# Expert gather path on the Pool queue: small integer adds into a scratch tile between semaphore waits and the dynamic copies and indirect DMAs

A Trainium2 kernel in raw Bass, reviewed for correctness before it was run.

## The reference

~~~python
import jax, jax.numpy as jnp
from jax import lax
import numpy as np
D_MODEL = 1024
BATCH = 1
SEQ = 128
DEPTH = 1
DEC_BATCH = 1
DEC_SEQ = 512
PAST_LEN = 256
GRID_W = 64
D_CONV = 512
CONV_K = 31
D_MLSTM = 512
N_HEADS = 4
HEAD_DIM = D_MLSTM // N_HEADS
CHUNK = 64
N_GROUPS = 4
EXPERTS_PER_GROUP = 4
N_EXPERTS = N_GROUPS * EXPERTS_PER_GROUP
TOP_K_IN_GROUP = 2
D_EXPERT = 256
N_ADA = 6
EPS = 1e-6
N_IN = 2 * D_CONV + 4 * D_MLSTM + 4 * N_HEADS + 2 * D_MODEL
kernel_name = 'hybrid_conv_mlstm_hmoe_diffusion_step'
def _in_splits():
    s0 = D_CONV
    s1 = 2 * D_CONV
    s2 = s1 + D_MLSTM
    s3 = s2 + D_MLSTM
    s4 = s3 + D_MLSTM
    s5 = s4 + D_MLSTM
    s6 = s5 + 4 * N_HEADS
    s7 = s6 + D_MODEL
    return [s0, s1, s2, s3, s4, s5, s6, s7]
def rms_norm(x, g):
    x32 = x.astype(jnp.float32)
    y = x32 * lax.rsqrt(jnp.mean(x32 * x32, axis=-1, keepdims=True) + EPS)
    return (y * g.astype(jnp.float32)).astype(x.dtype)
def layer_norm(x, g, b):
    x32 = x.astype(jnp.float32)
    mu = jnp.mean(x32, axis=-1, keepdims=True)
    xc = x32 - mu
    y = xc * lax.rsqrt(jnp.mean(xc * xc, axis=-1, keepdims=True) + EPS)
    return (y * g.astype(jnp.float32) + b.astype(jnp.float32)).astype(x.dtype)
def depthwise_conv(u, w, b, grid_w):
    B, T, C = u.shape
    if grid_w is not None:
        rows = T // grid_w
        u = u.reshape(B * rows, grid_w, C)
    y = lax.conv_general_dilated(
        u, w[:, None, :].astype(u.dtype), window_strides=(1,),
        padding=[(CONV_K // 2, CONV_K // 2)],
        dimension_numbers=('NWC', 'WIO', 'NWC'), feature_group_count=C)
    return (y + b.astype(y.dtype)).reshape(B, T, C)
def mlstm_dir(q, k, v, i_pre, f_pre, C0, n0, m0):
    B, H, T, Dh = q.shape
    nc = T // CHUNK
    q = q.astype(jnp.float32) * (HEAD_DIM ** -0.5)
    k = k.astype(jnp.float32)
    v = v.astype(jnp.float32)
    li = i_pre.astype(jnp.float32)
    lf = jax.nn.log_sigmoid(f_pre.astype(jnp.float32))
    def chunks(a):
        return jnp.moveaxis(a.reshape(a.shape[:2] + (nc, CHUNK) + a.shape[3:]), 2, 0)
    causal = jnp.tril(jnp.ones((CHUNK, CHUNK), dtype=bool))
    def step(carry, xs):
        C, n, m = carry
        qc, kc, vc, ic, lfc = xs
        bcum = jnp.cumsum(lfc, axis=-1)
        dmat = bcum[..., :, None] - bcum[..., None, :] + ic[..., None, :]
        dmat = jnp.where(causal, dmat, -jnp.inf)
        m_inter = bcum + m[..., None]
        m_t = jnp.maximum(m_inter, jnp.max(dmat, axis=-1))
        w_intra = jnp.exp(dmat - m_t[..., None])
        w_inter = jnp.exp(m_inter - m_t)
        s = jnp.einsum('bhtd,bhsd->bhts', qc, kc) * w_intra
        num = jnp.einsum('bhts,bhsd->bhtd', s, vc) + w_inter[..., None] * jnp.einsum('bhtd,bhde->bhte', qc, C)
        den = jnp.sum(s, axis=-1) + w_inter * jnp.einsum('bhtd,bhd->bht', qc, n)
        h = num / jnp.maximum(jnp.abs(den), jnp.exp(-m_t))[..., None]
        b_last = bcum[..., -1]
        g = b_last[..., None] - bcum + ic
        m_new = jnp.maximum(b_last + m, jnp.max(g, axis=-1))
        wk = jnp.exp(g - m_new[..., None])
        decay = jnp.exp(b_last + m - m_new)
        C_new = decay[..., None, None] * C + jnp.einsum('bhs,bhsd,bhse->bhde', wk, kc, vc)
        n_new = decay[..., None] * n + jnp.einsum('bhs,bhsd->bhd', wk, kc)
        return (C_new, n_new, m_new), h
    init = (C0.astype(jnp.float32), n0.astype(jnp.float32), m0.astype(jnp.float32))
    (C, n, m), h = lax.scan(step, init, (chunks(q), chunks(k), chunks(v), chunks(li), chunks(lf)))
    h = jnp.moveaxis(h, 0, 2).reshape(B, H, T, Dh)
    return h, (C, n, m)
def bi_mlstm(q, k, v, ig, fg, C0, n0, m0):
    hf, (Cf, nf, mf) = mlstm_dir(q, k, v, ig[:, 0], fg[:, 0], C0[:, 0], n0[:, 0], m0[:, 0])
    flip = lambda a: jnp.flip(a, axis=2)
    hb, (Cb, nb, mb) = mlstm_dir(flip(q), flip(k), flip(v), flip(ig[:, 1]), flip(fg[:, 1]),
                                 C0[:, 1], n0[:, 1], m0[:, 1])
    h = hf + flip(hb)
    return h, (jnp.stack([Cf, Cb], axis=1), jnp.stack([nf, nb], axis=1), jnp.stack([mf, mb], axis=1))
def hier_moe(h, p):
    B, T, D = h.shape
    x = h.reshape(B * T, D)
    gl = (x @ p['w_rg']).astype(jnp.float32) + p['b_rg'].astype(jnp.float32)
    gp = jax.nn.softmax(gl, axis=-1)
    gp_sel, gsel = lax.top_k(gp, 1)
    el = (x @ p['w_re']).astype(jnp.float32) + p['b_re'].astype(jnp.float32)
    el = el.reshape(-1, N_GROUPS, EXPERTS_PER_GROUP)
    el_sel = jnp.take_along_axis(el, gsel[:, :, None], axis=1)[:, 0]
    ep = jax.nn.softmax(el_sel, axis=-1)
    topv, topi = lax.top_k(ep, TOP_K_IN_GROUP)
    topv = topv / jnp.sum(topv, axis=-1, keepdims=True)
    weights = gp_sel * topv
    idx = gsel * EXPERTS_PER_GROUP + topi
    combine = jnp.einsum('nk,nke->ne', weights, jax.nn.one_hot(idx, N_EXPERTS, dtype=jnp.float32))
    combine = combine.astype(h.dtype)
    g = jnp.einsum('nd,edf->nef', x, p['w_e_gate'])
    u = jnp.einsum('nd,edf->nef', x, p['w_e_up'])
    act = jax.nn.silu(g) * u * combine[:, :, None]
    out = jnp.einsum('nef,efd->nd', act, p['w_e_down'])
    return out.reshape(B, T, D)
def trunk_layer(x, mod, C0, n0, m0, grid_w, p):
    B, T, _ = x.shape
    shift1, scale1, gate1, shift2, scale2, gate2 = (mod[:, i, None, :] for i in range(N_ADA))
    h = rms_norm(x, p['norm1_g']) * (1 + scale1) + shift1
    z = h @ p['w_in'] + p['b_in']
    a, ga, q, k, v, o, g_if, g_ma, g_mb = jnp.split(z, _in_splits(), axis=-1)
    u = a * jax.nn.sigmoid(ga)
    u = depthwise_conv(u, p['w_dw'], p['b_dw'], grid_w)
    u = jax.nn.silu(layer_norm(u, p['conv_ln_g'], p['conv_ln_b']))
    br_a = u @ p['w_conv_out']
    to_heads = lambda t: t.reshape(B, T, N_HEADS, HEAD_DIM).transpose(0, 2, 1, 3)
    g_if = (g_if.reshape(B, T, 2, 2, N_HEADS) + p['b_gates']).transpose(0, 2, 3, 4, 1)
    hm, st = bi_mlstm(to_heads(q), to_heads(k), to_heads(v), g_if[:, :, 0], g_if[:, :, 1], C0, n0, m0)
    hm = hm * lax.rsqrt(jnp.mean(hm * hm, axis=-1, keepdims=True) + EPS)
    hm = hm.transpose(0, 2, 1, 3).reshape(B, T, D_MLSTM) * p['mlstm_hn_g'].astype(jnp.float32)
    hm = (jax.nn.sigmoid(o.astype(jnp.float32)) * hm).astype(x.dtype)
    br_b = hm @ p['w_mlstm_out']
    mixed = (jax.nn.sigmoid(g_ma) * br_a + jax.nn.sigmoid(g_mb) * br_b) @ p['w_o']
    x = x + gate1 * mixed
    h2 = rms_norm(x, p['norm2_g']) * (1 + scale2) + shift2
    x = x + gate2 * hier_moe(h2, p)
    return x, st
def setup_inputs(seed: int = 0) -> dict:
    key = jax.random.key(seed)
    ks = jax.random.split(key, 32)
    nrm = lambda k, shape, s: jax.random.normal(k, shape, jnp.float32) * s
    D = D_MODEL
    f_bias = jnp.linspace(3.0, 6.0, N_HEADS, dtype=jnp.float32)
    gate_sel = jnp.array([0.0, 1.0], jnp.float32)[None, None, :, None]
    b_gates = nrm(ks[12], (DEPTH, 2, 2, N_HEADS), 0.1) + gate_sel * f_bias
    return {
        'x_prompt': nrm(ks[0], (BATCH, SEQ, D), 1.0),
        'x_sample': nrm(ks[1], (DEC_BATCH, DEC_SEQ, D), 1.0),
        'state_C': nrm(ks[2], (DEC_BATCH, DEPTH, 2, N_HEADS, HEAD_DIM, HEAD_DIM), 0.3),
        'state_n': nrm(ks[3], (DEC_BATCH, DEPTH, 2, N_HEADS, HEAD_DIM), 0.3),
        'state_m': nrm(ks[4], (DEC_BATCH, DEPTH, 2, N_HEADS), 0.5),
        'c': nrm(ks[5], (DEC_BATCH, D), 1.0),
        'c_ctx': nrm(ks[6], (D,), 1.0),
        'norm1_g': 1.0 + nrm(ks[7], (DEPTH, D), 0.05),
        'w_ada': nrm(ks[8], (DEPTH, D, N_ADA * D), 0.5 * D ** -0.5),
        'b_ada': nrm(ks[9], (DEPTH, N_ADA * D), 0.02),
        'w_in': nrm(ks[10], (DEPTH, D, N_IN), D ** -0.5),
        'b_in': nrm(ks[11], (DEPTH, N_IN), 0.02),
        'b_gates': b_gates,
        'w_dw': nrm(ks[13], (DEPTH, CONV_K, D_CONV), CONV_K ** -0.5),
        'b_dw': nrm(ks[14], (DEPTH, D_CONV), 0.02),
        'conv_ln_g': 1.0 + nrm(ks[15], (DEPTH, D_CONV), 0.05),
        'conv_ln_b': nrm(ks[16], (DEPTH, D_CONV), 0.02),
        'w_conv_out': nrm(ks[17], (DEPTH, D_CONV, D), D_CONV ** -0.5),
        'mlstm_hn_g': 1.0 + nrm(ks[18], (DEPTH, D_MLSTM), 0.05),
        'w_mlstm_out': nrm(ks[19], (DEPTH, D_MLSTM, D), D_MLSTM ** -0.5),
        'w_o': nrm(ks[20], (DEPTH, D, D), D ** -0.5),
        'norm2_g': 1.0 + nrm(ks[21], (DEPTH, D), 0.05),
        'w_rg': nrm(ks[22], (DEPTH, D, N_GROUPS), D ** -0.5),
        'b_rg': nrm(ks[23], (DEPTH, N_GROUPS), 0.01),
        'w_re': nrm(ks[24], (DEPTH, D, N_EXPERTS), D ** -0.5),
        'b_re': nrm(ks[25], (DEPTH, N_EXPERTS), 0.01),
        'w_e_gate': nrm(ks[26], (DEPTH, N_EXPERTS, D, D_EXPERT), D ** -0.5),
        'w_e_up': nrm(ks[27], (DEPTH, N_EXPERTS, D, D_EXPERT), D ** -0.5),
        'w_e_down': nrm(ks[28], (DEPTH, N_EXPERTS, D_EXPERT, D), D_EXPERT ** -0.5),
        'norm_final_g': 1.0 + nrm(ks[29], (D,), 0.05),
    }
def reference(x_prompt, x_sample, state_C, state_n, state_m, c, c_ctx, norm1_g, w_ada, b_ada,
              w_in, b_in, b_gates, w_dw, b_dw, conv_ln_g, conv_ln_b, w_conv_out, mlstm_hn_g,
              w_mlstm_out, w_o, norm2_g, w_rg, b_rg, w_re, b_re, w_e_gate, w_e_up, w_e_down,
              norm_final_g):
    B = x_prompt.shape[0]
    zC = jnp.zeros((B, 2, N_HEADS, HEAD_DIM, HEAD_DIM), jnp.float32)
    zn = jnp.zeros((B, 2, N_HEADS, HEAD_DIM), jnp.float32)
    zm = jnp.zeros((B, 2, N_HEADS), jnp.float32)
    xp, xs = x_prompt, x_sample
    new_C, new_n, new_m = [], [], []
    for l in range(DEPTH):
        p = {
            'norm1_g': norm1_g[l], 'w_in': w_in[l], 'b_in': b_in[l], 'b_gates': b_gates[l],
            'w_dw': w_dw[l], 'b_dw': b_dw[l], 'conv_ln_g': conv_ln_g[l], 'conv_ln_b': conv_ln_b[l],
            'w_conv_out': w_conv_out[l], 'mlstm_hn_g': mlstm_hn_g[l], 'w_mlstm_out': w_mlstm_out[l],
            'w_o': w_o[l], 'norm2_g': norm2_g[l], 'w_rg': w_rg[l], 'b_rg': b_rg[l], 'w_re': w_re[l],
            'b_re': b_re[l], 'w_e_gate': w_e_gate[l], 'w_e_up': w_e_up[l], 'w_e_down': w_e_down[l],
        }
        mod_ctx = (jax.nn.silu(c_ctx)[None, :] @ w_ada[l] + b_ada[l]).reshape(1, N_ADA, D_MODEL)
        mod_lat = (jax.nn.silu(c) @ w_ada[l] + b_ada[l]).reshape(-1, N_ADA, D_MODEL)
        xp, (Cl, nl, ml) = trunk_layer(xp, mod_ctx, zC, zn, zm, None, p)
        new_C.append(Cl)
        new_n.append(nl)
        new_m.append(ml)
        xs, _ = trunk_layer(xs, mod_lat, state_C[:, l], state_n[:, l], state_m[:, l], GRID_W, p)
    new_state_C = jnp.stack(new_C, axis=1)
    new_state_n = jnp.stack(new_n, axis=1)
    new_state_m = jnp.stack(new_m, axis=1)
    y_prompt = rms_norm(xp, norm_final_g)
    y_sample = rms_norm(xs, norm_final_g)
    return (y_prompt, y_sample, new_state_C, new_state_n, new_state_m)
_drawn_inputs = setup_inputs
def setup_inputs(seed=0):
    import zlib
    import numpy as np
    out = dict(_drawn_inputs(seed))
    spreads = {}
    factors = {'state_C': 8.0,
     'state_n': 8.0,
     'state_m': 8.0,
     'b_dw': 8.0,
     'conv_ln_g': 6.649,
     'conv_ln_b': 7.014,
     'mlstm_hn_g': 8.0,
     'norm2_g': 2.88,
     'b_rg': 8.0,
     'b_re': 7.197}
    for name, (base, spread) in spreads.items():
        noise = np.random.default_rng([zlib.crc32(name.encode()), seed]).standard_normal(out[name].shape)
        drawn = base * np.exp(spread * noise) if base else spread * noise
        out[name] = __import__('jax').numpy.asarray(drawn.astype(out[name].dtype))
    for name, factor in factors.items():
        out[name] = (out[name] * factor).astype(out[name].dtype)
    return out
~~~

## The kernel before

This version passed the check below.

Parts that the change does not touch are left out, as marked.

~~~python
from contextlib import ExitStack
import concourse.bass as bass
from concourse import mybir
P = 128
D = 1024
KT = D // P
TP, TL = 128, 512
T = TP + TL
NT = T // P
HALF = T // 2
H, HD = 4, 128
DI = H * HD
CT = DI // P
CK = 31
PADW = CK // 2
GW = 64
ROWS = TL // GW
PITCH = GW + PADW
U0 = PADW
U1 = PADW + TP + PADW
UW = U1 + ROWS * PITCH
YW = UW - 2 * PADW
NE, GE, NG = 16, 4, 4
DE = 256
CAP = P
OVER = 9
NB = NE + OVER
NS = NB + NB % 2
CH = 2048
NRAW = 3
EPS = 1e-6
QS = HD ** -0.5
NEG = -1e30
F32, F32R, BF16, I32 = mybir.dt.float32, mybir.dt.float32r, mybir.dt.bfloat16, mybir.dt.int32
ALU = mybir.AluOpType
ACT = mybir.ActivationFunctionType
AX = mybir.AxisListType.X
MUL, ADD, SUB, MAX, MIN = ALU.mult, ALU.add, ALU.subtract, ALU.max, ALU.min
V_CTX, V_C, V_G1, V_BSH, V_BSC, V_BA, V_BGA, V_BQ, V_BK, V_BV, V_BO, V_BMA, V_BMB, V_BDW, V_LG, V_LB, V_HN, NV = (
    0, 8, 16, 24, 32, 40, 44, 48, 52, 56, 60, 64, 72, 80, 84, 88, 92, 96)
C_A, C_GA, C_Q, C_K, C_V, C_O, C_IF = 0, 512, 1024, 1536, 2048, 2560, 3072
C_MA, C_MB = C_IF + 16, C_IF + 16 + D
# ... lines 43 to 66 left out
UNITS = units()
G0 = len(UNITS)
WCOL = {"a": C_A, "ga": C_GA, "q": C_Q, "k": C_K, "v": C_V, "o": C_O, "gma": C_MA, "gmb": C_MB}
ZKINDS = tuple(WCOL)
# ... lines 71 to 83 left out
TILES, TILES_OF = psum_tiles()
TILE_AT = {m: n for n, m in enumerate(TILES)}
UNIT_AT = {m: n for n, m in enumerate(UNITS)}
def chunk_order(first):
    return [0, 1, 2, 3, 4] if first == 0 else [0, 4, 3, 2, 1]
def build(nc, a, out):
    top = ExitStack()
    block_stack = ExitStack()
    def sem(name):
        return top.enter_context(nc.semaphore(name))
    def keep(name, shape, dt=F32):
        return top.enter_context(nc.sbuf_tensor(name, shape, dt))
    mod_d = nc.dram_tensor("mod_d", [4, 4 * D], F32, kind="Internal").ap()
    h2_d = nc.dram_tensor("h2_d", [T, D], F32, kind="Internal").ap()
    y_d = nc.dram_tensor("y_d", [NS * CAP, D], F32, kind="Internal").ap()
    ident = keep("ident", [P, P])
    identb = keep("identb", [P, P], BF16)
    ones = keep("ones", [P, P])
    onesb = keep("onesb", [P, P], BF16)
    mask = keep("mask", [P, 2, P], BF16)
    vcol = keep("vcol", [P, NV])
    taps = keep("taps", [P, CK * CT])
    cs = keep("cs", [P, 16])
    cst = keep("cst", [P, KT, 4], F32R)
    sel4 = keep("sel4", [4, 2])
    modrow = keep("modrow", [4, 256])
    mod1 = keep("mod1", [P, 16, 2])
    sh1 = keep("sh1", [P, KT, 2])
    sc1 = keep("sc1", [P, KT, 2])
    gbias = keep("gbias", [64, 4])
    m0 = keep("m0", [64, 1])
    rms = keep("rms", [P, 32])
    bqs = keep("bqs", [P, CT])
    lgs = keep("lgs", [P, CT])
    raw = keep("raw", [P, NRAW, CH])
    wh0 = keep("wh0", [P, 3, CH], F32R)
    wl0 = keep("wl0", [P, 3, CH], F32R)
    K = 1024
    spans = []
    def place(name, at, shape, dt=F32):
        with ExitStack() as s:
            if at:
                s.enter_context(nc.sbuf_tensor(f"gap_{name}", [P, int(at)], mybir.dt.uint8))
            t = s.enter_context(nc.sbuf_tensor(name, shape, dt))
        return t
    hh = place("hh", 0, [P, KT, T], F32R)
    hl = place("hl", 20 * K, [P, KT, T], F32R)
    qt = place("qt", 40 * K, [P, H, T])
    kt = place("kt", 50 * K, [P, H, T])
    ktok = place("ktok", 60 * K, [P, H, NT, HD])
    VT0 = 70 * K
    vtok = place("vtok", VT0, [P, H, NT, HD + 1])
    SG0 = 80 * K + 256
    sga = place("sga", SG0, [P, KT, T])
    CV0 = 100 * K + 256
    conv = place("conv", CV0, [P, 5, UW + 2])
    SM0 = 115 * K + 768
    rrow = place("rrow", SM0, [64, T])
    tokg = place("tokg", SM0 + 2560, [P, 3, NT, 8])
    decay = place("decay", SM0 + 3072, [P, 8, NT])
    wt = place("wt", SM0 + 3328, [P, 2, P])
    pt = place("pt", SM0 + 4352, [P, 2, P])
    kw = place("kw", SM0 + 5376, [P, 2, P])
    st = place("st", SM0 + 6400, [P, T])
    cn = place("cn", SM0 + 8960, [P, 2, HD + 1])
    inter = place("inter", SM0 + 8960 + 1056, [P, HD + 1])
    num = place("num", SM0 + 8960 + 1056 + 544, [P, NT, HD + 1])
    dn = place("dn", SM0 + 8960 + 1056 + 544 + 2592, [P, 3, NT])
    cn0 = place("cn0", SM0 + 13248, [P, 2, HD + 1])
    cout = place("cout", SM0 + 13248 + 1056, [P, HD + 1])
    gsum = place("gsum", SM0 + 13248 + 1056 + 544, [64, 2])
    mprev = place("mprev", SM0 + 13248 + 1056 + 576, [64, NT])
    mend = place("mend", SM0 + 13248 + 1056 + 608, [64, 1])
    hf = place("hf", CV0 + 3 * 4 * (UW + 2), [P, NT, HD])
    lnm = place("lnm", SM0, [P, YW])
    lnr = place("lnr", SM0 + 3072, [P, YW])
    lsq = place("lsq", SM0 + 6144, [P, 2, YW])
    hsq = place("hsq", 50 * K, [P, H * NT, HD])
    hrs = place("hrs", SM0 + 12288, [P, 3, H * NT])
    junk = place("junk", SG0, [P, NT, D])
    x5 = place("x5", 40 * K, [P, NT, D])
    vrow = place("vrow", 60 * K, [NV, P])
    drow = place("drow", 61 * K, [CK * CT, P])
    wgr = place("wgr", 62 * K, [P, KT, 16])
    wgh = place("wgh", 63 * K, [P, KT, P], F32R)
    wgl = place("wgl", 67 * K, [P, KT, P], F32R)
    xt = place("xt", SG0, [P, KT, T])
    sgt = place("sgt", 40 * K, [P, 2, T])
    at = place("at", 45 * K, [P, 2, T])
    vt = place("vt", SG0, [P, 2, T])
    gz = place("gz", SG0 + 5 * K, [P, 6, T])
    sgb = place("sgb", 40 * K, [P, KT, T])
    hmt = place("hmt", VT0, [P, H, T])
    ml = place("ml", 40 * K, [P, KT, T], F32R)
    mh = place("mh", SG0, [P, KT, T], F32R)
    mrg = place("mrg", SM0, [P, 2, 2, T])
    x2 = place("x2", 0, [P, NT, D])
    mk = place("mk", 20 * K, [5, 2, D])
    g2n = place("g2n", 28 * K, [P, D])
    tmp = place("tmp", 126 * K, [P, 2, 256])
    bg1 = place("bg1", 60 * K, [P, 2, D])
    bsh = place("bsh", 68 * K, [P, 2, D])
    bsc = place("bsc", CV0, [P, 2, D])
    R0 = CV0 + 8 * K
    lg = place("lg", R0, [P, NT, 20])
    wr = place("wr", R0 + 512, [P, KT, 20])
    rb = place("rb", R0 + 1536, [P, 20])
    iota = place("iota", R0 + 2 * K, [P, P])
    upper = place("upper", R0 + 2560, [P, P], BF16)
    wgt = place("wgt", R0 + 3 * K, [P, NT, 2])
    row_i = place("row_i", R0 + 3 * K + 64, [P, NT, 2], I32)
    slot_i = place("slot_i", R0 + 3 * K + 128, [P, NS], I32)
    expert_i = place("expert_i", R0 + 4 * K + 640, [P, NS], I32)
    pairs_i = place("pairs_i", R0 + 4 * K + 768, [P, 1], I32)
    sel5 = place("sel5", R0 + 3 * K + 320, [5, 2, P])
    h2t = place("h2t", 40 * K, [P, 2, KT, P])
    r1 = place("r1", 48 * K, [P, 20, NT * NE])
    oa = place("oa", 56 * K, [P, 2, NT, P], BF16)
    ob = place("ob", 59 * K, [P, 2, NT, 2, NS], BF16)
    obh = place("obh", 62 * K, [P, NT, NS])
    orow = place("orow", 64 * K, [P, NS - NE, NE])
    picks = place("picks", 65 * K, [P, NT, NE], BF16)
    h2 = place("h2", 20 * K, [P, NT, D])
    scol = place("scol", R0 + 4 * K + 512, [5, 2])
    tokcol = place("tokcol", R0 + 4 * K + 576, [P, 1])
    wh1 = place("wh1", 20 * K, [P, 3, CH], F32R)
    wl1 = place("wl1", 44 * K, [P, 3, CH], F32R)
    xh = place("xh", 68 * K, [P, 2, KT, P], F32R)
    xl = place("xl", 76 * K, [P, 2, KT, P], F32R)
    xg = place("xg", 84 * K, [P, 2, D])
    yy = place("yy", 92 * K, [P, 2, D])
    sil = place("sil", CV0, [P, DE])
    act_ = place("act", CV0 + K, [P, DE])
    slot_b = place("slot_b", CV0 + 4 * K, [P, 2], I32)
    ah = place("ah", CV0 + 2 * K, [P, 2, P], F32R)
    al = place("al", CV0 + 3 * K, [P, 2, P], F32R)
    bg2 = place("bg2", R0 + 5 * K, [P, 2, D])
    gfb = place("gfb", R0 + 13 * K, [P, D])
    ya = place("ya", 20 * K, [P, NT, D])
    yb = place("yb", 40 * K, [P, NT, D])
    yo = place("yo", 60 * K, [P, NT, D])
    fsq = place("fsq", 84 * K, [P, D])
    hsqr = place("hsqr", 76 * K, [P, D])
    plane = lambda n, w: r1[:, n, 0:NT * w].rearrange("p (t w) -> p t w", w=w)
    rexp = [plane(0, NG), plane(1, 1)]
    psum = top.enter_context(nc.psum_tensor("psum", [P, 8, 512], F32))
    flat = psum[:, :, :].rearrange("p b n -> p (b n)")
    x_in, vec_in, gw_in, late_in = sem("x_in"), sem("vec_in"), sem("gw_in"), sem("late_in")
    state_in = [sem(f"state_in{i}") for i in range(2)]
    raw_in = [sem(f"raw_in{i}") for i in range(NRAW)]
    consts = sem("consts")
    late_consts = sem("late_consts")
    hi_done = sem("hi_done")
    lo_done = sem("lo_done")
    z_done = sem("z_done")
    z_free = sem("z_free")
    act_step = sem("act_step")
    dve_step = sem("dve_step")
    pe_start, cols_done = sem("pe_start"), sem("cols_done")
    x_ss, x_inv, x_rstd, x_scaled = sem("x_ss"), sem("x_inv"), sem("x_rstd"), sem("x_scaled")
    xt_turned, xt_free = sem("xt_turned"), sem("xt_free")
    cs_done, cst_hi, cst_lo = sem("cs_done"), sem("cst_hi"), sem("cst_lo")
    gate_in, wg_hi, wg_lo = sem("gate_in"), sem("wg_hi"), sem("wg_lo")
    tiny_done = sem("tiny_done")
    mod_st = sem("mod_st")
    h_hi, h_lo = sem("h_hi"), sem("h_lo")
    h_mod = sem("h_mod")
    u_done = sem("u_done")
    turn_done, turn_free = sem("turn_done"), sem("turn_free")
    gsum_done = sem("gsum_done")
    gate_abs, gate_ln, gate_max = sem("gate_abs"), sem("gate_ln"), sem("gate_max")
    gate_rows, gate_pe, gate_tables = sem("gate_rows"), sem("gate_pe"), sem("gate_tables")
    r_done = sem("r_done")
    st_done, st_free = sem("st_done"), sem("st_free")
    w_done = sem("w_done")
    p_done = sem("p_done")
    mm_done = sem("mm_done")
    t_done = sem("t_done")
    num_done = sem("num_done")
    cout_st, m_st = sem("cout_st"), sem("m_st")
    hn_inv, hn_rstd, hn_scaled, hn_pe, hmt_done = (
        sem(n) for n in ("hn_inv", "hn_rstd", "hn_scaled", "hn_pe", "hmt_done"))
    o_done = sem("o_done")
    conv_step, ln_pe, ln_cent, ln_sq, ln_inv, ln_rstd, ln_norm, ln_y = (
        sem(n) for n in ("conv_step", "ln_pe", "ln_cent", "ln_sq", "ln_inv", "ln_rstd", "ln_norm", "ln_y"))
    sga_done = sem("sga_done")
    b_hi, b_lo = sem("b_hi"), sem("b_lo")
    ab_done, ab_free = sem("ab_done"), sem("ab_free")
    m_sum, m_hi, m_lo = sem("m_sum"), sem("m_hi"), sem("m_lo")
    gb_in = [sem(f"gb_in{i}") for i in range(2)]
    gb_pe, gb_free, gb_dve = sem("gb_pe"), sem("gb_free"), sem("gb_dve")
    bsc_done = sem("bsc_done")
    x2_in, x2_done = sem("x2_in"), sem("x2_done")
    wo_done, wo_free = sem("wo_done"), sem("wo_free")
    h2_ss, h2_inv, h2_rstd, h2_dve, h2_pe, h2_ev, lg_done, lg_free = (
        sem(n) for n in ("h2_ss", "h2_inv", "h2_rstd", "h2_dve", "h2_pe", "h2_ev", "lg_done", "lg_free"))
    h2_st = sem("h2_st")
    rt_x, rt_exp, rt_pe = sem("rt_x"), sem("rt_exp"), sem("rt_pe")
    picked, hots, tables = sem("picked"), sem("hots"), sem("tables")
    e_hi, e_lo, d_hi, d_lo, e_used = (sem(n) for n in ("e_hi", "e_lo", "d_hi", "d_lo", "e_used"))
    slot_set = sem("slot_set")
    xg_in = [sem(f"xg_in{i}") for i in range(2)]
    xt_done, x_hi, x_lo = sem("xt_done"), sem("x_hi"), sem("x_lo")
    gu_done, sil_done, act_done, at_done, a_hi, a_lo, dn_done = (
        sem(n) for n in ("gu_done", "sil_done", "act_done", "at_done", "a_hi", "a_lo", "dn_done"))
    y_act, y_dve = sem("y_act"), sem("y_dve")
    y_st = [sem(f"y_st{i}") for i in range(2)]
    yg_in = [sem(f"yg_in{i}") for i in range(NT)]
    f_scaled, f_both, f_gated, f_sum, f_ss, f_inv, f_rstd, f_out = (
        sem(n) for n in ("f_scaled", "f_both", "f_gated", "f_sum", "f_ss", "f_inv", "f_rstd", "f_out"))
    f_st = sem("f_st")
    VROWS = [(V_CTX, a["c_ctx"]), (V_C, a["c"][0]), (V_G1, a["norm1_g"][0]),
             (V_BSH, a["b_ada"][0, 0:2 * D]), (V_BA, a["b_in"][0, C_A:C_Q]), (V_BQ, a["b_in"][0, C_Q:C_IF]),
             (V_BMA, a["b_in"][0, C_MA:C_MB + D]), (V_BDW, a["b_dw"][0]), (V_LG, a["conv_ln_g"][0]),
             (V_LB, a["conv_ln_b"][0]), (V_HN, a["mlstm_hn_g"][0])]
    def wsrc(kind, i):
        if kind == "ada":
            return a["w_ada"][0, :, i * 256:(i + 1) * 256].rearrange("(k p) n -> p k n", p=P)
        if kind in WCOL:
            c = WCOL[kind] + i * 256
            return a["w_in"][0, :, c:c + 256].rearrange("(k p) n -> p k n", p=P)
        if kind in ("wc", "wm"):
            w = a["w_conv_out" if kind == "wc" else "w_mlstm_out"]
            return w[0, :, i * 512:(i + 1) * 512].rearrange("(k p) n -> p k n", p=P)
        return a["w_o"][0, :, i * 256:(i + 1) * 256].rearrange("(k p) n -> p k n", p=P)
    def chunk(t, slot, rows):
        return t[:, slot, :].rearrange("p (k n) -> p k n", k=rows)
    def lat(plane, width):
        return conv[:, plane, width:width + ROWS * PITCH].rearrange("p (r w) -> p r w", w=PITCH)[:, :, 0:GW]
    def accp(c):
        return 4 if c == 0 else c - 1
    CHAINS = [(h, d) for h in range(H) for d in range(2)]
    hooks = {}
    def raw_owner(g):
        return (g - G0) % 3
    def raw_landed(eng, g):
        eng.wait_ge(raw_in[g % NRAW], 16 * (g // NRAW + 1))
    VEC_IN = 16 * (len(VROWS) + 1)
    GATE_IN = 16 * 8 + 32
    def chunk_used(eng, g):
        kind, i = UNITS[g]
        if TILES_OF[g]:
            eng.wait_ge(z_done, TILES_OF[g][-1][0] + 1)
        elif kind in ("wc", "wm"):
            eng.wait_ge(ab_done, 8 * (i + 1))
        else:
            eng.wait_ge(wo_done, NT * (i + 1))
    def split_matmuls(pe, dst, pairs):
        n = 3 * len(pairs)
        k = 0
        for lh, ll, rh, rl in pairs:
            for left, right in ((lh, rh), (lh, rl), (ll, rh)):
                mm = pe.matmul(dst, left, right, start=(k == 0), stop=(k == n - 1))
                k += 1
        return mm
    def load_mod(eng, j):
        if j >= 2:
            eng.wait_ge(gb_pe, 4 * (j - 1))
        eng.dma_start(mk[0:4, j % 2, :], mod_d[:, j * D:(j + 1) * D]).then_inc(gb_in[j % 2], 16)
        eng.dma_start(mk[4:5, j % 2, :], a["b_ada"][0:1, (j + 2) * D:(j + 3) * D]).then_inc(gb_in[j % 2], 16)
    def h2_out(act, t):
        act.wait_ge(h2_dve, t + 1)
        act.dma_start(h2_d[t * P:(t + 1) * P, :], h2[:, t, :]).then_inc(h2_st, 16)
        if t >= 2:
            act.wait_ge(lg_done, t - 1)
        for q in range(2):
            act.wait_ge(h2_pe, 2 * t + q + 1)
            act.activation(h2t[:, t % 2, 4 * q:4 * q + 4, :],
                           psum[:, (2 * t + q) % 4, :].rearrange("p (k n) -> p k n", k=4), ACT.Copy).then_inc(h2_ev, 1)
    def routing(dve, then):
        four = lambda n: r1[:, n, 0:80].rearrange("p (t g e) -> p t g e", t=NT, g=NG)
        full = lambda n: r1[:, n, 0:80].rearrange("p (t e) -> p t e", t=NT)
        col = lambda n: r1[:, n, 0:NT]
        over = lambda ap, w: ap.unsqueeze(2).to_broadcast([P, NT, w])
        desc = r1[:, 19, 0:NG]
        then(dve.tensor_scalar(desc, iota[:, 0:NG], -1.0, float(NG), MUL, ADD))
        def first_max(src, top, hot, t1, t2):
            then(dve.tensor_reduce(top, src, AX, MAX))
            then(dve.tensor_tensor(t1, src, over(top, NG), ALU.is_ge))
            then(dve.tensor_tensor(t1, t1, desc.unsqueeze(1).to_broadcast([P, NT, NG]), MUL))
            then(dve.tensor_reduce(t2, t1, AX, MAX))
            then(dve.tensor_tensor(hot, t1, over(t2, NG), ALU.is_equal))
        gl, el = lg[:, :, 0:NG], lg[:, :, NG:20].rearrange("p t (g e) -> p t g e", g=NG)
        first_max(gl, col(2), plane(3, NG), plane(4, NG), col(5))
        dve.tensor_tensor(rexp[0], gl, over(col(2), NG), SUB).then_inc(rt_x, 1)
        then(dve.tensor_tensor(four(6), el, plane(3, NG).unsqueeze(3).to_broadcast([P, NT, NG, GE]), MUL))
        then(dve.tensor_reduce(plane(7, GE), four(6).rearrange("p t g e -> p t e g"), AX, ADD))
        first_max(plane(7, GE), col(8), plane(9, GE), plane(4, GE), col(5))
        then(dve.scalar_tensor_tensor(out=plane(10, GE), in0=plane(9, GE), scalar=NEG, in1=plane(7, GE), op0=MUL, op1=ADD))
        first_max(plane(10, GE), col(11), plane(12, GE), plane(4, GE), col(5))
        dve.tensor_tensor(r1[:, 1, 0:NT], col(11), col(8), SUB).then_inc(rt_x, 1)
        for n, hot in ((13, 9), (14, 12)):
            then(dve.tensor_tensor(four(n), plane(3, NG).unsqueeze(3).to_broadcast([P, NT, NG, GE]),
                                   plane(hot, GE).unsqueeze(2).to_broadcast([P, NT, NG, GE]), MUL))
        dve.tensor_tensor(picks[:, :, :], full(13), full(14), ADD).then_inc(picked, 1)
        dve.wait_ge(rt_exp, 2)
        then(dve.tensor_reduce(col(5), rexp[0], AX, ADD))
        then(dve.reciprocal(col(5), col(5)))
        then(dve.tensor_scalar(col(4), r1[:, 1, 0:NT], 1.0, None, ADD))
        then(dve.reciprocal(col(4), col(4)))
        then(dve.tensor_tensor(wgt[:, :, 0], col(4), col(5), MUL))
        then(dve.tensor_tensor(wgt[:, :, 1], wgt[:, :, 0], r1[:, 1, 0:NT], MUL))
        dve.wait_ge(rt_pe, 1)
        pos, q, cnt, ov, incl, base, blk, s = full(2), full(6), r1[:, 7, 0:NE], r1[:, 8, 0:NE], r1[:, 9, 0:NE], r1[:, 10, 0:NE], full(11), full(12)
        then(dve.tensor_copy(pos, psum[:, 5, 0:NT * NE].rearrange("p (t e) -> p t e", t=NT)))
        then(dve.tensor_copy(cnt, psum[:, 5, NT * NE:(NT + 1) * NE]))
        then(dve.tensor_scalar(q, pos, float(CAP), None, ALU.is_ge))
        then(dve.tensor_scalar(ov, cnt, float(CAP), None, ALU.is_gt))
        for k in range(2, -(-T // CAP)):
            then(dve.scalar_tensor_tensor(out=q, in0=pos, scalar=float(k * CAP), in1=q, op0=ALU.is_ge, op1=ADD))
            then(dve.scalar_tensor_tensor(out=ov, in0=cnt, scalar=float(k * CAP), in1=ov, op0=ALU.is_gt, op1=ADD))
        then(dve.tensor_tensor_scan(incl, ones[:, 0:NE], ov, 0.0, MUL, ADD))
        then(dve.tensor_tensor(base, incl, ov, SUB))
        then(dve.scalar_tensor_tensor(out=base, in0=base, scalar=float(NE - 1), in1=iota[:, 0:NE], op0=ADD, op1=SUB))
        wide = lambda ap: ap.unsqueeze(1).to_broadcast([P, NT, NE])
        then(dve.tensor_tensor(blk, q, wide(base), ADD))
        then(dve.tensor_scalar(full(15), q, 0.0, None, ALU.is_gt))
        then(dve.tensor_tensor(blk, blk, full(15), MUL))
        then(dve.tensor_tensor(blk, blk, wide(iota[:, 0:NE]), ADD))
        then(dve.scalar_tensor_tensor(out=s, in0=q, scalar=-float(CAP), in1=pos, op0=MUL, op1=ADD))
        for i, hot in enumerate((13, 14)):
            then(dve.tensor_tensor(full(15), full(hot), blk, MUL))
            then(dve.tensor_reduce(col(16), full(15), AX, ADD))
            then(dve.tensor_tensor(full(15), full(hot), s, MUL))
            then(dve.tensor_reduce(col(17), full(15), AX, ADD))
            then(dve.scalar_tensor_tensor(out=col(18), in0=col(16), scalar=float(CAP), in1=col(17), op0=MUL, op1=ADD))
            then(dve.tensor_copy(row_i[:, :, i], col(18)))
            then(dve.tensor_tensor(oa[:, i, :, :], iota[:, :].unsqueeze(1).to_broadcast([P, NT, P]), over(col(17), P),
                                   ALU.is_equal))
            then(dve.tensor_tensor(obh[:, :, :], iota[:, 0:NS].unsqueeze(1).to_broadcast([P, NT, NS]), over(col(16), NS),
                                   ALU.is_equal))
            then(dve.tensor_scalar(ob[:, i, :, 0, :], obh[:, :, :], tokcol[:, :], None, MUL))
            ins = dve.tensor_tensor(ob[:, i, :, 1, :], obh[:, :, :], over(iota[:, 0:NT], NS), MUL)
            if i == 0:
                then(ins)
        ins.then_inc(hots, 1)
        dve.wait_ge(hots, 1)
        over_e = r1[:, 17, 0:NS - NE]
        then(dve.tensor_tensor(orow[:, :, :], iota[:, 0:NS - NE].unsqueeze(2).to_broadcast([P, NS - NE, NE]),
                               incl.unsqueeze(1).to_broadcast([P, NS - NE, NE]), ALU.is_ge))
        then(dve.tensor_reduce(over_e, orow[:, :, :], AX, ADD))
        then(dve.tensor_scalar(over_e, over_e, float(NE - 1), None, MIN))
        dve.tensor_copy(expert_i[:, 0:NE], iota[:, 0:NE])
        dve.tensor_copy(expert_i[:, NE:NS], over_e)
        odds, pairs = r1[:, 18, 0:(NS - NE) // 2], r1[:, 18, 8:9]
        then(dve.tensor_scalar(odds, iota[:, 0:NS - NE:2], incl[:, NE - 1:NE], None, ALU.is_lt))
        then(dve.tensor_reduce(pairs, odds, AX, ADD))
        dve.tensor_copy(pairs_i[:, :], pairs)
        dve.wait_ge(rt_pe, 2)
        then(dve.tensor_copy(r1[:, 16, 0:2 * NS], psum[:, 6, 0:2 * NS]))
        then(dve.scalar_tensor_tensor(out=r1[:, 17, 0:NS], in0=r1[:, 16, NS:2 * NS], scalar=float(P), in1=r1[:, 16, 0:NS],
                                      op0=MUL, op1=ADD))
        dve.tensor_copy(slot_i[:, :], r1[:, 17, 0:NS]).then_inc(tables, 1)
    def pair_count(eng):
        eng.wait_ge(tables, 1)
        return eng.value_load(pairs_i[0:1, 0:1], min_val=0, max_val=(NS - NE) // 2) + NE // 2
    def over_pairs(eng, pairs, body):
        body(0, True, False)
        with eng.Fori(1, pairs - 1) as j:
            body(j, False, False)
        body(pairs - 1, False, True)
    def experts_pool(pool):
        pool.wait_ge(h2_st, 16 * NT)
        pairs = pair_count(pool)
        def gather(j, s, count):
            pool.tensor_copy(slot_b[:, s:s + 1], slot_i[:, bass.ds(count, 1)]).then_inc(slot_set, 1)
            pool.wait_ge(slot_set, count + 1)
            pool.indirect_dma_start(out=xg[:, s, :], out_offset=None, in_=h2_d,
                                    in_offset=bass.IndirectOffsetOnAxis(ap=slot_b[:, s:s + 1], axis=0),
                                    bounds_check=T - 1).then_inc(xg_in[s], 16)
        def body(j, first, last):
            for s in range(2):
                b = 2 * j + s
                if not last:
                    pool.wait_ge(xt_done, 2 * b + 2)
                    gather(j + 1, s, b + 2)
                pool.wait_ge(d_hi, b + 1)
                pool.tensor_tensor((wl0, wl1)[s][:, 2, :], raw[:, (G0 + 2) % NRAW, :],
                                   (wh0, wh1)[s][:, 2, :].bitcast(F32), SUB).then_inc(d_lo, 1)
        gather(0, 0, 0)
        gather(0, 1, 1)
        over_pairs(pool, pairs, body)
        for i in range(2):
            pool.wait_ge(y_st[i], 16 * pairs)
        for t in range(NT):
            for i, buf in enumerate((ya, yb)):
                pool.indirect_dma_start(out=buf[:, t, :], out_offset=None, in_=y_d,
                                        in_offset=bass.IndirectOffsetOnAxis(ap=row_i[:, t, i:i + 1], axis=0),
                                        bounds_check=NS * CAP - 1).then_inc(yg_in[t], 16)
    block = top.enter_context(nc.Block())
    @block.sync
    def _(sp):
        for t in range(NT):
            src = a["x_prompt"][0] if t == 0 else a["x_sample"][0, (t - 1) * P:t * P, :]
            sp.dma_start(x5[:, t, :], src).then_inc(x_in, 16)
        for g, (kind, i) in enumerate(UNITS):
            if g >= NRAW:
                sp.wait_ge(lo_done, g - NRAW + 1)
            src = wsrc(kind, i)
            sp.dma_start(chunk(raw, g % NRAW, src.shape[1]), src).then_inc(raw_in[g % NRAW], 16)
        def block_weights(b, pick):
            for c, name in enumerate(("w_e_gate", "w_e_up", "w_e_down")):
                g = G0 + c
                if isinstance(b, int) and b == 0:
                    sp.wait_ge(lo_done, g - NRAW + 1)
                elif c == 2:
                    sp.wait_ge(d_lo, b)
                else:
                    sp.wait_ge(e_lo, 2 * b + c - 1)
                src = pick(a[name])
                sp.dma_start(chunk(raw, g % NRAW, src.shape[1]), src).then_inc(raw_in[g % NRAW], 16)
        for b in range(2):
            block_weights(b, lambda w: w[0, b, :, :].rearrange("(k p) n -> p k n", p=P))
        pairs = pair_count(sp)
        with sp.Fori(1, pairs) as j:
            for s in range(2):
                e = sp.value_load(expert_i[0:1, bass.ds(2 * j + s, 1)], min_val=0, max_val=NE - 1)
                block_weights(2 * j + s, lambda w: w[0, bass.ds(e, 1), :, :].rearrange("a (k p) n -> p (a k) n", p=P))
    @block.gpsimd
    def _(pool):
        pool.memset(ident[:, :], 0.0).then_inc(consts, 1)
        pool.memset(identb[:, :], 0.0).then_inc(consts, 1)
        pool.memset(ones[:, :], 1.0).then_inc(consts, 1)
        pool.memset(onesb[:, :], 1.0).then_inc(consts, 1)
        pool.memset(mask[:, :, :], 0.0).then_inc(consts, 1)
        pool.memset(conv[:, :, :], 0.0).then_inc(consts, 1)
        pool.memset(wgh[:, :, :].bitcast(F32), 0.0).then_inc(consts, 1)
        pool.memset(wgl[:, :, :].bitcast(F32), 0.0).then_inc(consts, 1)
        pool.memset(gbias[:, :], 0.0).then_inc(consts, 1)
        pool.memset(m0[:, :], 0.0).then_inc(consts, 1)
        pool.wait_ge(consts, 10)
        for t in (ident, identb):
            pool.affine_select(out=t[:, :], in_=t[:, :], compare_op=ALU.not_equal, fill=1.0, base=0,
                               pattern=[[-1, P]], channel_multiplier=1).then_inc(consts, 1)
        pool.affine_select(out=mask[:, 0, :], in_=mask[:, 0, :], compare_op=ALU.is_ge, fill=NEG, base=0,
                           pattern=[[1, P]], channel_multiplier=-1).then_inc(consts, 1)
        pool.affine_select(out=mask[:, 1, :], in_=mask[:, 1, :], compare_op=ALU.is_ge, fill=NEG, base=0,
                           pattern=[[-1, P]], channel_multiplier=1).then_inc(consts, 1)
        for g in range(G0):
            if g == UNIT_AT["v", 0] - 1:
                pool.wait_ge(h_lo, KT)
                pool.memset(gz[0:64, 5, :], 1.0).then_inc(consts, 1)
                pool.wait_ge(consts, 15)
                pool.memset(gz[0:32, 5, 0:T:P], 0.0).then_inc(consts, 1)
                pool.memset(gz[32:64, 5, P - 1:T:P], 0.0).then_inc(consts, 1)
                pool.wait_ge(consts, 17)
            pool.wait_ge(hi_done, g + 1)
            pool.tensor_tensor(wl0[:, g % 3, :], raw[:, g % NRAW, :], wh0[:, g % 3, :].bitcast(F32),
                               SUB).then_inc(lo_done, 1)
        experts_pool(pool)
    @block.tensor
    def _(pe):
        def turn(dst, src, n=P):
            return pe.transpose(dst, src, ident[0:n, 0:n])
        pe.wait_ge(consts, 14)
        pe.wait_ge(vec_in, VEC_IN)
        turn(psum[:, 4, 0:NV], vrow[:, :], NV)
        turn(psum[:, 4, 128:128 + CK * CT], drow[:, :], CK * CT).then_inc(pe_start, 1)
        for t in range(NT):
            pe.wait_ge(x_scaled, t + 1)
            for q in range(2):
                n = 2 * t + q
                if n >= 4:
                    pe.wait_ge(xt_free, n - 3)
                for k in range(4):
                    mm = turn(psum[:, n % 4, k * P:(k + 1) * P], x5[:, t, (4 * q + k) * P:(4 * q + k + 1) * P])
                mm.then_inc(xt_turned, 1)
        pe.wait_ge(xt_free, 2 * NT)
        pe.wait_ge(cst_lo, 1)
        def tiny(n):
            pe.wait_ge(z_free, TILE_AT["ada", n] + 1)
            for j in range(2):
                mm = pe.matmul(psum[:, 6, 4 * n + 2 * j:4 * n + 2 * j + 2], modrow[:, j * P:(j + 1) * P], sel4[:, :],
                               start=True, stop=True)
            mm.then_inc(tiny_done, 1)
        def open_tile(tile):
            if tile >= 2:
                pe.wait_ge(z_free, tile - 1)
            return 2 * (tile % 2)
        def gemm(tile, wh, wl, hook=None):
            p = open_tile(tile)
            for k in range(KT):
                pe.wait_ge(h_lo, k + 1)
                for x, (w, r) in enumerate(((wh(k), hh), (wh(k), hl), (wl(k), hh))):
                    for q in range(2):
                        mm = pe.matmul(psum[:, p + q, 0:HALF], w, r[:, k, q * HALF:(q + 1) * HALF],
                                       start=(k == 0 and x == 0), stop=(k == KT - 1 and x == 2))
                if hook:
                    hook(k)
            mm.then_inc(z_done, 1)
        def turn_tokens(kind, h):
            pe.wait_ge(z_free, TILE_AT[kind, h] + 1)
            n = h if kind == "v" else H + h
            if n:
                pe.wait_ge(turn_free, n)
            src = vt[:, h % 2, :] if kind == "v" else kt[:, h, :]
            for t in range(NT):
                mm = turn(flat[:, 4 * 512 + t * P:4 * 512 + (t + 1) * P], src[:, t * P:(t + 1) * P])
            mm.then_inc(turn_done, 1)
        def gates_turn():
            pe.wait_ge(gate_rows, 1)
            pe.wait_ge(turn_free, 2 * H)
            for t in range(NT):
                turn(flat[:, 4 * 512 + t * P:4 * 512 + (t + 1) * P], gz[:, 4, t * P:(t + 1) * P])
            for t in range(NT):
                turn(psum[:, 6, t * 64:(t + 1) * 64], gz[0:64, 3, t * P:(t + 1) * P], 64)
            for ci, (h, d) in enumerate(CHAINS):
                col = 64 + 32 * d + h
                mm = pe.matmul(psum[:, 7, ci * NT:(ci + 1) * NT], ident[64:128, col:col + 1].to_broadcast([64, P]),
                               gz[64:128, 4, (0 if d else P - 1):T:P], start=True, stop=True)
            mm.then_inc(gate_pe, 1)
        def exponents(ci):
            h, d = CHAINS[ci]
            if ci:
                pe.wait_ge(w_done, NT * ci)
            row = ident[0:64, 32 * d + h:32 * d + h + 1].to_broadcast([64, P])
            pe.matmul(psum[:, 4, :], row, rrow[:, P:T], start=True, stop=False)
            pe.matmul(psum[:, 4, :], identb[:, :], mask[:, d:d + 1, :].to_broadcast([P, 4, P]), start=False, stop=True)
            pe.matmul(psum[:, 5, 0:P], row, rrow[:, 0:P], start=True, stop=False)
            pe.matmul(psum[:, 5, 0:P], identb[:, :], mask[:, d, :], start=False, stop=True).then_inc(r_done, 1)
# ... lines 604 to 835 left out
    def _(act):
# ... lines 837 to 841 left out
        pair = lambda tile, rows=slice(0, P): psum[rows, 2 * (tile % 2):2 * (tile % 2) + 2, 0:HALF]
        halves = lambda ap: ap.rearrange("p (q n) -> p q n", q=2)
        for row, src in VROWS:
            n = src.shape[0] // P
# ... lines 846 to 1151 left out
    def _(dve):
# ... lines 1153 to 1262 left out
        NSTEP = NT * len(CHAINS)
# ... lines 1264 to 1467 left out
_INS = ["x_prompt", "x_sample", "state_C", "state_n", "state_m", "c", "c_ctx", "norm1_g", "w_ada", "b_ada", "w_in", "b_in",
        "b_gates", "w_dw", "b_dw", "conv_ln_g", "conv_ln_b", "w_conv_out", "mlstm_hn_g", "w_mlstm_out", "w_o", "norm2_g",
        "w_rg", "b_rg", "w_re", "b_re", "w_e_gate", "w_e_up", "w_e_down", "norm_final_g"]
_OUTS = [("y_prompt", (1, TP, D)), ("y_sample", (1, TL, D)), ("new_C", (1, 1, 2, H, HD, HD)), ("new_n", (1, 1, 2, H, HD)),
         ("new_m", (1, 1, 2, H))]
def kernel(**inputs):
# ... lines 1474 to 1478 left out
    for name in _INS:
        x = np.ascontiguousarray(inputs[name])
        arrays[f"in_{name}"] = x
        a[name] = nc.dram_tensor(f"in_{name}", x.shape, mybir.dt.from_np(x.dtype), kind="ExternalInput").ap()
    for name, shape in _OUTS:
        out[name] = nc.dram_tensor(f"out_{name}", shape, F32, kind="ExternalOutput").ap()
# ... lines 1485 to 1488 left out
~~~

## The change

The Pool queue gathers token rows for each expert block and later the expert outputs, using indirect DMAs whose offsets sit in `slot_b` and `row_i`. The change puts a one-column int32 add after the `slot_set`, `xt_done` and `y_st` waits, so that an ordinary Pool compute instruction follows each wait before the dynamic copy or indirect DMA. The sums go to a three-column scratch tile `tick` that nothing reads. The gathered data and the semaphore protocol stay as they were.

~~~diff
--- before.py
+++ after.py
@@ -216,8 +216,9 @@
     act_ = place("act", CV0 + K, [P, DE])
     slot_b = place("slot_b", CV0 + 4 * K, [P, 2], I32)
     ah = place("ah", CV0 + 2 * K, [P, 2, P], F32R)
     al = place("al", CV0 + 3 * K, [P, 2, P], F32R)
+    tick = place("tick", CV0 + 4 * K + 64, [P, 3], I32)
     bg2 = place("bg2", R0 + 5 * K, [P, 2, D])
     gfb = place("gfb", R0 + 13 * K, [P, D])
     ya = place("ya", 20 * K, [P, NT, D])
     yb = place("yb", 40 * K, [P, NT, D])
@@ -444,19 +445,23 @@
         body(pairs - 1, False, True)
     def experts_pool(pool):
         pool.wait_ge(h2_st, 16 * NT)
         pairs = pair_count(pool)
+        def carry(n, ap):
+            pool.tensor_tensor(tick[:, n:n + 1], ap, ap, ADD)
         def gather(j, s, count):
             pool.tensor_copy(slot_b[:, s:s + 1], slot_i[:, bass.ds(count, 1)]).then_inc(slot_set, 1)
             pool.wait_ge(slot_set, count + 1)
+            carry(0, slot_b[:, s:s + 1])
             pool.indirect_dma_start(out=xg[:, s, :], out_offset=None, in_=h2_d,
                                     in_offset=bass.IndirectOffsetOnAxis(ap=slot_b[:, s:s + 1], axis=0),
                                     bounds_check=T - 1).then_inc(xg_in[s], 16)
         def body(j, first, last):
             for s in range(2):
                 b = 2 * j + s
                 if not last:
                     pool.wait_ge(xt_done, 2 * b + 2)
+                    carry(1, slot_i[:, 0:1])
                     gather(j + 1, s, b + 2)
                 pool.wait_ge(d_hi, b + 1)
                 pool.tensor_tensor((wl0, wl1)[s][:, 2, :], raw[:, (G0 + 2) % NRAW, :],
                                    (wh0, wh1)[s][:, 2, :].bitcast(F32), SUB).then_inc(d_lo, 1)
@@ -464,8 +469,9 @@
         gather(0, 1, 1)
         over_pairs(pool, pairs, body)
         for i in range(2):
             pool.wait_ge(y_st[i], 16 * pairs)
+        carry(2, row_i[:, 0, 0:1])
         for t in range(NT):
             for i, buf in enumerate((ya, yb)):
                 pool.indirect_dma_start(out=buf[:, t, :], out_offset=None, in_=y_d,
                                         in_offset=bass.IndirectOffsetOnAxis(ap=row_i[:, t, i:i + 1], axis=0),
~~~

## The check

The check is the build for the chip, then a run in the instruction-level simulator with its race detector on. The run must end, and the outputs must be finite and agree with the reference within bounds. The ways it can end:

A. it passes
B. a data race: two accesses to the same memory (SBUF, PSUM or DRAM) that nothing orders, a PSUM bank conflict among them
C. a semaphore race: a wait that different increments can meet, or an increment or clear that is not ordered with a wait and can change what the wait sees
D. deadlock or hang: instructions wait on each other for ever, whether the build finds the cycle, the simulator stops, or the run times out
E. NaN or inf turns up in an output or on the way
F. wrong values: finite, but they differ from the reference by more than the check allows
G. a read of memory that was never written or still holds another tile's data, or an access out of bounds
H. the build refuses the kernel: no space, an operand or instruction that the hardware rules do not allow, or a check of the builder such as low-precision accumulation
I. the chip stops the program with an error

## The review, before the run

**Placement of `tick`.** It starts at `CV0 + 4*K + 64` and takes 12 bytes per partition. `slot_b` ends at `CV0 + 4K + 8`, and `al` fills `CV0 + 3K` to `CV0 + 4K`. `sil`, `act_` and `ah` lie lower. `yy` ends at 100K, below `CV0` = 100K + 256, and `R0` is `CV0 + 8K`. Nothing live in the expert phase overlaps it, and neither do the final tiles `ya`, `yb`, `yo`, `bg2` and `gfb`.

**Earlier tenant.** `tick` covers `bsc[:, 1, 16:19]`; `slot_b` covers `bsc[:, 1, 0:2]` and was already accepted there. Pool writes neither until `pool.wait_ge(h2_st, 16 * NT)` and the `tables` wait in `pair_count`. The h2 stores follow `h2_dve`, and `tables` comes from a later DVE instruction. The `bsc` readers are therefore ordered before both tiles. `conv` and its chunks are older still.

**Write after write on `tick[:, 0]`.** `carry` has no increment, so ordering must come from elsewhere. Gather k issues a `carry(0, ...)`. Gather k+1 issues the `slot_b` copy with `.then_inc(slot_set, 1)` and waits for `count + 1`. That copy is later in the same in-order Pool queue, so its completion covers the previous add. Counts 0 and 1 come from the two opening gathers; 2, 3 and onward come from `b + 2`. Every next `carry(0, ...)` has such a wait in front of it, across the peeled first body, the `Fori` and the peeled last body, which gathers nothing.

**Write after write on `tick[:, 1]`.** Each `carry(1, slot_i[:, 0:1])` is followed by `gather`, which contains a `slot_set` wait on a later Pool instruction. The next `carry(1, ...)` is behind it. `tick[:, 2]` is written once. The three columns are disjoint bytes.

**Reads.**
- `carry(0, ...)` reads `slot_b[:, s:s + 1]` after the wait for the copy that wrote it.
- The next overwrite of that column comes two gathers later. The intervening `slot_set` wait covers the add's read. The DMA's own read of the offsets keeps its old ordering through `xg_in` and `xt_done`.
- `slot_i` is written whole by the DVE instruction that increments `tables`. `row_i` is written earlier on DVE. Pool has waited for `tables`, so neither read is uninitialised or racing. Both tiles stay untouched afterwards.

**Waits in front of DMAs.** No wait was removed. The add sits between `pool.wait_ge(slot_set, count + 1)` and the indirect DMA on the same queue, so the DMA still issues after the wait. The same holds for `xt_done`, which frees `xg[:, s, :]`, and for both `y_st` waits before reading `y_d`.

**Semaphores and progress.** `carry` adds no increment and no wait, so the totals of `slot_set`, `xg_in`, `d_lo` and `yg_in` are unchanged. The add depends only on data already present. It delays Pool slightly but cannot block it, so there is no new cycle with SP, PE or DVE.

**Operand rules.** Output and inputs are all `[P, 1]` int32 in SBUF, starting at partition 0. `row_i[:, 0, 0:1]` drops the integer dimension and gives `[P, 1]`. The Trainium skill's GPSIMD Engine Reference says that an all-int32 `tensor_tensor` add is done natively and exactly there. The tile's byte address is a multiple of 32, so its alignment is fine. PSUM is not touched.

**Numerics.** `slot_i` holds token numbers below 640 and `row_i` rows below 26·128 = 3328, so doubling cannot overflow. No instruction reads `tick`, so no output can change.

**Least trusted place.** The add in `carry` is a Pool compute instruction with no `then_inc`, unlike the Pool memsets, copies and subtracts around it. Its repeated writes are safe only if a later Pool completion counts as covering earlier ones. The skill's GPSIMD reference warns that different Q7 cores are not ordered by program order, but here each core rewrites only its own partitions. The kernel already relies on later-completion ordering on DVE, where `pairs_i` is published by the later `tables` increment.

Chances: A 90%, B 4%, C 1%, D 1%, E 0.5%, F 0.5%, G 1%, H 1.5%, I 0.5%.

Forecast: A

## The result

The version passed the check.

## An earlier try

An earlier version of this change failed with a data race:

~~~text
RaceCondition: Single-core race (core 0)
WRITE(tick) without proper synchronization with prior op WRITE(tick) which is Pool instruction #79, but this WRITE is only synchronized with Pool instructions through #78.
Prior Instruction I-401 :  PL TensorTensor wait:S[slot_set]>=2 out=[dt.int32@tick_set:[[1, 128], [1, 1]]] in=[dt.int32@slot_b_set+1:[[2, 128], [1, 1]], dt.int32@slot_b_set+1:[[2, 128], [1, 1]]] op=AluOpType.add 
Current Instruction I-406 :  PL TensorTensor wait:S[xt_done]>=2 out=[dt.int32@tick_set:[[1, 128], [1, 1]]] in=[dt.int32@slot_b_set:[[2, 128], [1, 1]], dt.int32@slot_b_set:[[2, 128], [1, 1]]] op=AluOpType.add 
~~~

From that version to this one:

~~~diff
--- before.py
+++ after.py
@@ -211,19 +211,19 @@
     xh = place("xh", 68 * K, [P, 2, KT, P], F32R)
     xl = place("xl", 76 * K, [P, 2, KT, P], F32R)
     xg = place("xg", 84 * K, [P, 2, D])
     yy = place("yy", 92 * K, [P, 2, D])
     sil = place("sil", CV0, [P, DE])
     act_ = place("act", CV0 + K, [P, DE])
     slot_b = place("slot_b", CV0 + 4 * K, [P, 2], I32)
     ah = place("ah", CV0 + 2 * K, [P, 2, P], F32R)
     al = place("al", CV0 + 3 * K, [P, 2, P], F32R)
-    tick = place("tick", CV0 + 4 * K + 64, [P, 1], I32)
+    tick = place("tick", CV0 + 4 * K + 64, [P, 3], I32)
     bg2 = place("bg2", R0 + 5 * K, [P, 2, D])
     gfb = place("gfb", R0 + 13 * K, [P, D])
     ya = place("ya", 20 * K, [P, NT, D])
     yb = place("yb", 40 * K, [P, NT, D])
     yo = place("yo", 60 * K, [P, NT, D])
     fsq = place("fsq", 84 * K, [P, D])
     hsqr = place("hsqr", 76 * K, [P, D])
     plane = lambda n, w: r1[:, n, 0:NT * w].rearrange("p (t w) -> p t w", w=w)
     rexp = [plane(0, NG), plane(1, 1)]
@@ -440,43 +440,43 @@
         return eng.value_load(pairs_i[0:1, 0:1], min_val=0, max_val=(NS - NE) // 2) + NE // 2
     def over_pairs(eng, pairs, body):
         body(0, True, False)
         with eng.Fori(1, pairs - 1) as j:
             body(j, False, False)
         body(pairs - 1, False, True)
     def experts_pool(pool):
         pool.wait_ge(h2_st, 16 * NT)
         pairs = pair_count(pool)
-        def carry(ap):
-            pool.tensor_tensor(tick[:, :], ap, ap, ADD)
+        def carry(n, ap):
+            pool.tensor_tensor(tick[:, n:n + 1], ap, ap, ADD)
         def gather(j, s, count):
             pool.tensor_copy(slot_b[:, s:s + 1], slot_i[:, bass.ds(count, 1)]).then_inc(slot_set, 1)
             pool.wait_ge(slot_set, count + 1)
-            carry(slot_b[:, s:s + 1])
+            carry(0, slot_b[:, s:s + 1])
             pool.indirect_dma_start(out=xg[:, s, :], out_offset=None, in_=h2_d,
                                     in_offset=bass.IndirectOffsetOnAxis(ap=slot_b[:, s:s + 1], axis=0),
                                     bounds_check=T - 1).then_inc(xg_in[s], 16)
         def body(j, first, last):
             for s in range(2):
                 b = 2 * j + s
                 if not last:
                     pool.wait_ge(xt_done, 2 * b + 2)
-                    carry(slot_b[:, s:s + 1])
+                    carry(1, slot_i[:, 0:1])
                     gather(j + 1, s, b + 2)
                 pool.wait_ge(d_hi, b + 1)
                 pool.tensor_tensor((wl0, wl1)[s][:, 2, :], raw[:, (G0 + 2) % NRAW, :],
                                    (wh0, wh1)[s][:, 2, :].bitcast(F32), SUB).then_inc(d_lo, 1)
         gather(0, 0, 0)
         gather(0, 1, 1)
         over_pairs(pool, pairs, body)
         for i in range(2):
             pool.wait_ge(y_st[i], 16 * pairs)
-        carry(row_i[:, 0, 0:1])
+        carry(2, row_i[:, 0, 0:1])
         for t in range(NT):
             for i, buf in enumerate((ya, yb)):
                 pool.indirect_dma_start(out=buf[:, t, :], out_offset=None, in_=y_d,
                                         in_offset=bass.IndirectOffsetOnAxis(ap=row_i[:, t, i:i + 1], axis=0),
                                         bounds_check=NS * CAP - 1).then_inc(yg_in[t], 16)
     block = top.enter_context(nc.Block())
     @block.sync
     def _(sp):
         for t in range(NT):
~~~

## Which parts matter

Each of these was run through the same check:

- the change without its part at lines 451 to 451 (from `pool.indirect_dma_start(out=xg[:, s, :], out_offset=None, in_=h2_d,`) of the kernel before: passed the check

## Why

The pass turns on how rewrites of `tick` are ordered, because `carry` issues `pool.tensor_tensor(tick[:, n:n + 1], ap, ap, ADD)` without a `then_inc`. Nothing can wait on the add itself. Here it is covered by a wait on something that completes after it, a later Pool copy.

The earlier try shows that program order on Pool is not enough for the race detector. There `tick` was one column. I-401 waits for `slot_set` at 2 and reads `slot_b` at offset 1. The wait is `count + 1`, so `count` is 1, which is the add in `gather(0, 1, 1)`. I-406 waits for `xt_done` at 2, which is `2 * b + 2` with `b` = 0. It is the add at the top of the first body with `s` = 0.

Between the two adds Pool waits only for `xt_done`, which does not cover I-401 in this trip. The message says the second write is "only synchronized with Pool instructions through #78" while the first is #79. The last Pool increment that Pool had awaited was the `slot_b` copy just before that add, which fits #78. The word "through" suggests that waiting on one compute completion covers every earlier Pool compute instruction.

**Column 0.** After `carry(0, slot_b[:, s:s + 1])` the next write of the column is in the next `gather`. That gather first issues the `slot_b` copy with `.then_inc(slot_set, 1)` and then `pool.wait_ge(slot_set, count + 1)`. The copy is later in the queue than the old add, so the wait covers it. Counts run 0, 1, then `b + 2`, one per gather, across the peeled first body and the `Fori`. The last body gathers nothing.

**Column 1.** `carry(1, slot_i[:, 0:1])` is always followed by a `gather`, whose `slot_set` wait stands before the next write of column 1.

**Column 2.** It is written once, after the loop, and shares no bytes with the others. Whether it could have shared a column was not run.

**The input of the add in the body.** The earlier try read `slot_b[:, s:s + 1]` there, and the copy in `gather` then rewrote that same column with no Pool completion awaited between them. The passing version reads `slot_i`, which this phase never writes. The message names only the write of `tick`, so whether the old read would also have been reported was not run.

**`slot_b` after `carry(0, ...)`.** Its column is rewritten two gathers later. The `slot_set` wait of the gather between them covers the add's read.

**Placement.** `tick` starts 64 bytes after the start of `slot_b`, whose two int32 columns end at `CV0 + 4*K + 8`, and ends far below `R0`. The `tables` wait in `pair_count` precedes every add.

**Values and progress.** No instruction reads `tick`, no wait was removed, and no semaphore total changed.

The run without the inserted line before the gather's indirect DMA, `carry(0, slot_b[:, s:s + 1])`, also passed. The kernel before passed with no adds at all. The check therefore needs none of them, and nothing shown says what they gain. The step from the earlier try to this version changed the column count and the input together, so the runs do not separate the two, but the reported pair is a write of `tick` against a write of `tick`.

## On a chip

In the earlier try's message the `slot_set` and `xt_done` waits sit on the Pool adds, so an add may carry the wait for the indirect DMA behind it; that a chip holds the DMA back in the same way is not shown by any run. The Trainium skill's GPSIMD Engine Reference says consecutive Pool instructions are no barrier between the Q7 cores.

## The review in hindsight

The forecast was right. The deciding step was "`carry` has no increment, so ordering must come from elsewhere", followed by working out, for columns 0 and 1, that a later copy's `slot_set` wait stands before the next write, and that column 2 is written once. That is the distinction that separates this version from the earlier try, where two writes of one column had only an `xt_done` wait between them.

One supporting argument was weaker than it looked. Under the least trusted place the review adds that "each core rewrites only its own partitions". The earlier try had that same property and was still refused, so it closes nothing for this check. For the rewrites of `tick`, the `slot_set` argument carries the conclusion.

The review also says the DMA "still issues after the wait" without asking which instruction bears the wait. The tool message from the earlier try shows it on the add. The check passed with and without the adds, but putting an add behind each wait is what the change does, and the point stays open on a chip.

## What to carry to other kernels

When a compute instruction off TensorE without an increment writes a scratch tile repeatedly, find, for every pair of consecutive writes of the same bytes, an explicit drain of that engine or a wait that rests on the completion of the first write or of a later compute instruction in the same queue. Staying on one engine did not count for the race detector, even for a value that nobody reads. A wait on another engine's semaphore helps only if that semaphore depends on such a completion. Where no such wait or drain lies between two call sites, give each its own bytes, and still check a call site that runs more than once against its own earlier write.
